# A change to a kernel

A Trainium2 kernel in Tile for eight cores. Each change is traced through the code before it is run; then its result is given, and at the end why.

## The inputs

From the reference program:

~~~python
D_MODEL = 1024
BATCH = 1
SEQ = 1024
DEPTH = 1
ATTN_HEADS = 8
ATTN_HEAD_DIM = 64
ATTN_V_DIM = 2 * ATTN_HEAD_DIM
ATTN_WIDTH = ATTN_HEADS * 2 * ATTN_HEAD_DIM
Q_BLOCK = 128
CONV_WIDTH = 512
CONV_K = 3
POOL_WINDOWS = (2, 4, 8, 16)
POOL_GROUP = 128
POOL_WIDTH = POOL_GROUP * len(POOL_WINDOWS)
N_BRANCH = 3
D_FF = -(-8 * D_MODEL // (3 * 256)) * 256
EPS = 1e-6
OFF_Q = 0
OFF_K = OFF_Q + ATTN_WIDTH
OFF_V = OFF_K + ATTN_WIDTH
OFF_CB = OFF_V + ATTN_WIDTH
OFF_CC = OFF_CB + CONV_WIDTH
OFF_CH = OFF_CC + CONV_WIDTH
OFF_POOL = OFF_CH + CONV_WIDTH
OFF_GATE = OFF_POOL + POOL_WIDTH
IN_COLS = OFF_GATE + N_BRANCH * D_MODEL
kernel_name = "hybrid_diffattn_conv_pool_gated"
_drawn_inputs = setup_float32
def setup_float32(seed: int = 0) -> dict:
    key = jax.random.key(0)
    ks = jax.random.split(key, 24)
    f32 = jnp.float32
    nrm = lambda k, shape, fan_in: jax.random.normal(k, shape, f32) * fan_in ** -0.5
    gain = lambda k, shape: 1.0 + 0.02 * jax.random.normal(k, shape, f32)
    L, D = DEPTH, D_MODEL
    return {
        "x": jax.random.normal(ks[0], (BATCH, SEQ, D), f32),
        "g_pre_mix": gain(ks[1], (L, D)),
        "w_in": nrm(ks[2], (L, D, IN_COLS), D),
        "b_gate": 0.02 * jax.random.normal(ks[3], (L, N_BRANCH * D), f32),
        "lambda_q1": 0.1 * jax.random.normal(ks[4], (L, ATTN_HEAD_DIM), f32),
        "lambda_k1": 0.1 * jax.random.normal(ks[5], (L, ATTN_HEAD_DIM), f32),
        "lambda_q2": 0.1 * jax.random.normal(ks[6], (L, ATTN_HEAD_DIM), f32),
        "lambda_k2": 0.1 * jax.random.normal(ks[7], (L, ATTN_HEAD_DIM), f32),
        "subln_g": gain(ks[8], (L, ATTN_V_DIM)),
        "w_attn_proj": nrm(ks[9], (L, ATTN_WIDTH, D), ATTN_WIDTH),
        "conv_w": nrm(ks[10], (L, CONV_K, CONV_WIDTH), CONV_K),
        "w_conv_proj": nrm(ks[11], (L, CONV_WIDTH, D), CONV_WIDTH),
        "pool_w": nrm(ks[12], (L, len(POOL_WINDOWS), POOL_GROUP, POOL_GROUP), POOL_GROUP),
        "pool_scale": 1.0 + 0.1 * jax.random.normal(ks[13], (L, POOL_WIDTH), f32),
        "w_pool_proj": nrm(ks[14], (L, POOL_WIDTH, D), POOL_WIDTH),
        "w_out": nrm(ks[15], (L, D, D), D),
        "g_post_mix": gain(ks[16], (L, D)),
        "g_pre_ffn": gain(ks[17], (L, D)),
        "w_gate_up": nrm(ks[18], (L, D, 2 * D_FF), D),
        "w_down": nrm(ks[19], (L, D_FF, D), D_FF),
        "g_post_ffn": gain(ks[20], (L, D)),
    }
def setup_float32(seed=0):
    import zlib
    import numpy as np
    out = dict(_drawn_inputs(seed))
    spreads = {}
    factors = {'b_gate': 8.0,
     'lambda_k1': 4.161,
     'lambda_q2': 4.429,
     'subln_g': 6.254,
     'g_post_mix': 3.472,
     'g_pre_ffn': 3.462,
     'g_post_ffn': 18.538,
     'pool_scale': 2.692}
    for name, (base, spread) in spreads.items():
        noise = np.random.default_rng([zlib.crc32(name.encode()), seed]).standard_normal(out[name].shape)
        drawn = base * np.exp(spread * noise) if base else spread * noise
        out[name] = __import__('jax').numpy.asarray(drawn.astype(out[name].dtype))
    for name, factor in factors.items():
        out[name] = (out[name] * factor).astype(out[name].dtype)
    return out
def setup_inputs():
    return {k: jnp.asarray(v).astype(jnp.bfloat16) for k, v in setup_float32(0).items()}
~~~

## The kernel

This version passes the check below.

~~~python
import numpy as np
from concourse import mybir
import concourse.bass as bass
from concourse.libnrt import PhysicalAddress, get_dma_mask_from_physical, logical_to_physical_core_id
BF = mybir.dt.bfloat16
F32 = mybir.dt.float32
AF = mybir.ActivationFunctionType
ALU = mybir.AluOpType
AX = mybir.AxisListType
ET = mybir.EngineType
G8 = [list(range(8))]
EPS = 1e-6
NEG = -30000.0
OFF_Q, OFF_K, OFF_V = 0, 1024, 2048
OFF_CB, OFF_CC, OFF_CH, OFF_POOL, OFF_GATE = 3072, 3584, 4096, 4608, 5120
DFF = 2816
KB = 1024
PIECES = ((0, 384), (384, 256), (640, 256), (896, 128))
def input_shard_spec():
    return {}
def _bands():
    bf = mybir.dt.np(BF)
    t = np.zeros((8, 128, 8, 128), np.float64)
    a = np.arange(128)
    dist = a[None, :] - a[:, None]
    for r in range(8):
        w = 2 ** (r // 2 + 1)
        t[r, :, 0] = dist == 1
        t[r, :, 1] = dist == 2
        t[r, :, 2] = dist + 128 == 1
        t[r, :, 3] = dist + 128 == 2
        t[r, :, 4] = ((dist >= 0) & (dist < w)) / w - (dist == 0)
        t[r, :, 5] = (dist + 128 < w) / w
        first = ((dist >= 0) & (dist < w)) / np.minimum(a + 1, w)[None, :] - (dist == 0)
        t[r, :, 6] = first.astype(bf).astype(np.float64)
        t[r, :, 7] = first - t[r, :, 6]
    return t.astype(bf)
def kernel(tc, ins, outs):
    nc = tc.nc
    out = outs[0]
    sync, act, dve, pool, pe = nc.sync, nc.scalar, nc.vector, nc.gpsimd, nc.tensor
    btab = nc.inline_tensor(_bands(), name="band_table")
    w_in = ins["w_in"][0]
    x_in = ins["x"][0]
    pid = sync.partition_id()
    with (
        tc.sbuf_pool(name="big", bufs=1) as big,
        tc.sbuf_pool(name="mix", bufs=1) as mix,
        tc.sbuf_pool(name="con", bufs=1) as con,
        tc.sbuf_pool(name="tmp", bufs=2) as tmp,
        tc.psum_pool(name="ps", bufs=1) as psp,
        tc.manual_schedule(),
    ):
        def bt(shape, dt, name, off):
            return big.tile(shape, dt, name=name, offset=off)
        def mt(shape, dt, name, off, **kw):
            return mix.tile(shape, dt, name=name, offset=off, **kw)
        def ps1(shape=(128, 512), dt=F32):
            return psp.tile(list(shape), dt, name="b1", tag="b1", bufs=4)
        def pso(dt=F32):
            return ps1((128, 128), dt)[:]
        def ps2():
            return psp.tile([128, 1024], F32, name="b2", tag="b2", bufs=2)
        xsh = [bt([128, 4, 1024], BF, f"xs{h}", 8 * h * KB) for h in range(2)]
        xs = lambda i: xsh[i // 4][:, i % 4, :]
        xT = bt([128, 8, 1024], BF, "xT", 16 * KB)
        wi = bt([128, 8, 1024], BF, "wi", 32 * KB)
        wap = bt([128, 8, 1024], BF, "wap", 48 * KB)
        wcp = bt([128, 4, 1024], BF, "wcp", 64 * KB)
        wpp = bt([128, 4, 1024], BF, "wpp", 72 * KB)
        wo = bt([128, 8, 1024], BF, "wo", 80 * KB)
        guf = [bt([128, 8, 2, 512], BF, f"gu{b}", (96 + 16 * b) * KB) for b in range(3)]
        T = 144
        def ld_x(i):
            sync.dma_start(out=xs(i), in_=x_in[i * 128:(i + 1) * 128, :])
        def ld_w(dst0, n, src0, mul):
            sync.dma_start(
                out=wi[:, :, dst0:dst0 + n],
                in_=w_in[:, bass.ds(pid * mul + src0, n)].rearrange("(k p) n -> p k n", p=128),
            )
        quad = con.tile([128, 128], F32, name="quad")
        rows = con.tile([32, 128], BF, name="rows")
        R_GPRE, R_GFFN, R_PSC, R_BG, R_SUB, R_LAM = 0, 8, 16, 20, 23, 24
        pool.memset(rows[:], 0.0)
        ident = con.tile([128, 128], BF, name="ident")
        maskn = con.tile([128, 128], BF, name="maskn")
        pool.memset(ident[:], 0.0)
        pool.affine_select(out=ident[:], in_=ident[:], compare_op=ALU.not_equal, fill=1.0,
                           base=0, pattern=[[-1, 128]], channel_multiplier=1)
        ones = con.tile([128, 128], F32, name="ones")
        pool.memset(ones[:], 1.0)
        pool.memset(maskn[:], 0.0)
        pool.affine_select(out=maskn[:], in_=maskn[:], compare_op=ALU.is_ge, fill=NEG,
                           base=0, pattern=[[-1, 128]], channel_multiplier=1)
        mhalf = con.tile([128, 1], F32, name="mhalf")
        pool.memset(mhalf[:], -0.5)
        epst = con.tile([128, 1], F32, name="epst")
        pool.memset(epst[:], EPS)
        pool.memset(quad[:], 0.0)
        for k in range(-3, 4):
            pool.affine_select(out=quad[:], in_=quad[:], compare_op=ALU.not_equal, fill=1.0,
                               base=32 * k, pattern=[[-1, 128]], channel_multiplier=1)
        def row(r, src, n=1, w=128):
            sync.dma_start(out=rows[r:r + n, 0:w], in_=src)
        vec = lambda nm: ins[nm][0].rearrange("(c p) -> c p", p=128)
        ld_x(0)
        row(R_GPRE, vec("g_pre_mix"), 8)
        for i in range(1, 4):
            ld_x(i)
        ld_w(0, 128, OFF_Q, 128)
        ld_w(128, 128, OFF_K, 128)
        row(R_SUB, ins["subln_g"][0:1, :])
        row(R_BG, ins["b_gate"][0][bass.ds(pid * 384, 384)].rearrange("(c p) -> c p", p=128), 3)
        ld_w(256, 128, OFF_V, 128)
        row(R_LAM, ins["lambda_q1"][0:1, :], 1, 64)
        row(R_LAM + 1, ins["lambda_k1"][0:1, :], 1, 64)
        ld_x(4)
        row(R_LAM + 2, ins["lambda_q2"][0:1, :], 1, 64)
        row(R_LAM + 3, ins["lambda_k2"][0:1, :], 1, 64)
        ld_x(5)
        row(R_PSC, vec("pool_scale"), 4)
        row(R_GFFN, vec("g_pre_ffn"), 8)
        ld_x(6)
        ld_x(7)
        ld_w(384, 64, OFF_CB, 64)
        ld_w(448, 64, OFF_POOL, 64)
        ld_w(512, 64, OFF_CC, 64)
        ld_w(576, 64, OFF_CH, 64)
        cwb = con.tile([128, 3, 64], BF, name="cwb")
        sync.dma_start(out=cwb[:], in_=ins["conv_w"][0:1, :, bass.ds(pid * 64, 64)].to_broadcast([128, 3, 64]))
        ld_w(640, 384, OFF_GATE, 384)
        bands = mt([128, 8, 128], BF, "bands", 23 * KB)
        sync.dma_start(out=bands[:], in_=btab[bass.ds(pid, 1), :, :, :].rearrange("o p a b -> (o p) a b"))
        xown = con.tile([128, 1024], BF, name="xown")
        gpm = con.tile([128, 1024], BF, name="gpm")
        gpf = con.tile([128, 256], BF, name="gpf")
        poolw = mt([128, 4, 128], BF, "poolw", 25 * KB)
        sync.dma_start(out=xown[:], in_=x_in[bass.ds(pid * 128, 128), :])
        sync.dma_start(out=poolw[:], in_=ins["pool_w"][0].rearrange("g c d -> c g d"))
        sync.dma_start(out=wcp[:], in_=ins["w_conv_proj"][0].rearrange("(k p) n -> p k n", p=128))
        sync.dma_start(out=wpp[:], in_=ins["w_pool_proj"][0].rearrange("(k p) n -> p k n", p=128))
        for nm_, t_ in (("w_attn_proj", wap), ("w_out", wo)):
            for hf_ in range(2):
                sync.dma_start(out=t_[:, hf_ * 4:(hf_ + 1) * 4, :],
                               in_=ins[nm_][0][hf_ * 512:(hf_ + 1) * 512, :].rearrange("(k p) n -> p k n", p=128))
        sync.dma_start(out=gpm[:], in_=ins["g_post_mix"][0:1, :].to_broadcast([128, 1024]))
        for q in range(4):
            sync.dma_start(out=gpf[q * 32:(q + 1) * 32, :], in_=ins["g_post_ffn"][0:1, q * 256:(q + 1) * 256].to_broadcast([32, 256]))
        wgu = ins["w_gate_up"][0]
        def ld_gu(t, b):
            n = min(512, DFF - b * 512)
            for u in range(2):
                sync.dma_start(out=t[:, :, u, :n],
                               in_=wgu[:, u * DFF + b * 512:u * DFF + b * 512 + n].rearrange("(k p) n -> p k n", p=128))
        for b in range(3):
            ld_gu(guf[b], b)
        def rstd_of(dst, ss):
            pool.tensor_scalar(out=dst, in0=ss, scalar1=EPS, scalar2=None, op0=ALU.add)
            pool.tensor_tensor(out=dst, in0=dst, in1=mhalf[:].to_broadcast(list(dst.shape)), op=ALU.pow)
        cols = con.tile([128, 32], F32, name="cols")
        gpre = cols[:, R_GPRE:R_GPRE + 8]
        gffn = cols[:, R_GFFN:R_GFFN + 8]
        psc = cols[:, R_PSC:R_PSC + 4]
        bgh = con.tile([128, 3], F32, name="bgh")
        subs = con.tile([128, 1], F32, name="subs")
        nlam = con.tile([128, 1], F32, name="nlam")
        gprec = con.tile([128, 8], F32, name="gprec")
        def warm(cnt):
            p = ps2()
            for n in range(cnt):
                pe.matmul(p[:, 0:128], ident[:], maskn[:], start=True, stop=True)
        def small_g():
            p = psp.tile([128, 2048], BF, name="b2", tag="b2", bufs=2)
            pe.transpose(p[:, 0:8], rows[0:8, :], ident[0:8, 0:8])
            dve.tensor_copy(out=gprec[:], in_=p[:, 0:8])
        lp = con.tile([64, 2], F32, name="lp")
        def small_rest():
            p = ps1((128, 32), BF)
            pe.transpose(p[:], rows[:], ident[0:32, 0:32])
            dve.tensor_copy(out=cols[:], in_=p[:])
            for j in range(2):
                pool.tensor_tensor(out=lp[:, j:j + 1], in0=cols[0:64, R_LAM + 2 * j:R_LAM + 2 * j + 1],
                                   in1=cols[0:64, R_LAM + 2 * j + 1:R_LAM + 2 * j + 2], op=ALU.mult)
        def small_lam():
            p = ps1((128, 2))
            pe.matmul(p[:], ones[0:64, :], lp[:], start=True, stop=True)
            lexp = con.tile([128, 2], F32, name="lexp")
            act.activation(out=lexp[:], in_=p[:], func=AF.Exp)
            dve.scalar_tensor_tensor(out=nlam[:], in0=lexp[:, 1:2], scalar=-0.2, in1=lexp[:, 0:1], op0=ALU.add, op1=ALU.subtract)
            dve.tensor_scalar(out=subs[:], in0=cols[:, R_SUB:R_SUB + 1], scalar1=0.8, scalar2=None, op0=ALU.mult)
            dve.tensor_scalar(out=bgh[:], in0=cols[:, R_BG:R_BG + 3], scalar1=0.5, scalar2=None, op0=ALU.mult)
        xss = con.tile([128, 8], F32, name="xss")
        xr = con.tile([128, 8], F32, name="xr")
        Rb = bt([128, 512], F32, "Rb", 4 * KB)
        dg = bt([128, 4, 128], F32, "dg", 6 * KB)
        def junk_of(eng, w=1024):
            n = "ja" if eng is act else "jd"
            return tmp.tile([128, 1024], BF, name=n, tag=n, bufs=1)[:, :w]
        def sq(i, eng):
            junk = junk_of(eng)
            if eng is act:
                act.activation(out=junk, in_=xs(i), func=AF.Square, scale=1.0 / 32, accum_out=xss[:, i:i + 1])
            else:
                dve.scalar_tensor_tensor(out=junk, in0=xs(i), scalar=1.0 / 1024, in1=xs(i),
                                         op0=ALU.mult, op1=ALU.mult, accum_out=xss[:, i:i + 1])
        def rs4(h):
            s = slice(4 * h, 4 * h + 4)
            rstd_of(xr[:, s], xss[:, s])
        def xfirst():
            pts = [ps1((128, 1024), BF) for _ in range(4)]
            for i in range(4):
                for c in range(8):
                    pe.transpose(pts[c // 2][:, (c % 2) * 512 + i * 128:(c % 2) * 512 + (i + 1) * 128], xs(i)[:, c * 128:(c + 1) * 128], ident[:])
                sq(i, dve if i % 2 else act)
            rs4(0)
            for c in (0, 4, 1, 5, 2, 6, 3, 7):
                src = pts[c // 2][:, (c % 2) * 512:(c % 2) * 512 + 512]
                if c < 4:
                    dve.tensor_scalar(out=xT[:, c, 0:512], in0=src, scalar1=gprec[:, c:c + 1], scalar2=None, op0=ALU.mult)
                else:
                    act.activation(out=xT[:, c, 0:512], in_=src, func=AF.Copy, scale=gprec[:, c:c + 1])
        def rmm():
            for i in range(4):
                dve.tensor_scalar(out=dg[:, i, :], in0=ident[:], scalar1=xr[:, i:i + 1], scalar2=None, op0=ALU.mult)
            p = ps1()
            for i in range(4):
                pe.matmul(p[:, i * 128:(i + 1) * 128], ones[:], dg[:, i, :], start=True, stop=True)
            act.copy(out=Rb[:], in_=p[:])
        def xnorm1():
            rs4(1)
        def xscale1():
            for i in range(4, 8):
                dve.tensor_scalar(out=xs(i), in0=xs(i), scalar1=xr[:, i:i + 1], scalar2=None, op0=ALU.mult)
        def xtrans1(c0, c1):
            for c in range(c0, c1, 2):
                pt = ps1((128, 1024), BF)
                for cc_ in range(2):
                    for j in range(4):
                        pe.transpose(pt[:, (4 * cc_ + j) * 128:(4 * cc_ + j + 1) * 128], xsh[1][:, j, (c + cc_) * 128:(c + cc_ + 1) * 128], ident[:])
                for cc_ in range(2):
                    d = xT[:, c + cc_, 512:1024]
                    sr = pt[:, cc_ * 512:(cc_ + 1) * 512]
                    if c % 4 == 0:
                        dve.tensor_scalar(out=d, in0=sr, scalar1=gprec[:, c + cc_:c + cc_ + 1], scalar2=None, op0=ALU.mult)
                    else:
                        act.activation(out=d, in_=sr, func=AF.Copy, scale=gprec[:, c + cc_:c + cc_ + 1])
        qT = bt([128, 1024], BF, "qT", (T + 0) * KB)
        kT = bt([128, 1024], BF, "kT", (T + 2) * KB)
        V = bt([128, 8, 128], BF, "V", (T + 4) * KB)
        def proj_T(col, h):
            p = ps1()
            for n, k in enumerate((0, 4, 1, 5, 2, 6, 3, 7)):
                pe.matmul(p[:], wi[:, k, col:col + 128], xT[:, k, h * 512:(h + 1) * 512], start=(n == 0), stop=(n == 7))
            return p
        def qk(h, col, dst):
            p = proj_T(col, h)
            d = dst[:, h * 512:(h + 1) * 512]
            if h == 0:
                return lambda: dve.scalar_tensor_tensor(out=d, in0=p[:], scalar=1.0 if col else 0.125, in1=Rb[:], op0=ALU.mult, op1=ALU.mult)
            if col:
                dve.tensor_copy(out=d, in_=p[:])
            else:
                act.activation(out=d, in_=p[:], func=AF.Copy, scale=0.125)
        def v_(h):
            p = ps1()
            for j in range(4):
                s = 4 * h + j
                for k in range(8):
                    pe.matmul(p[:, j * 128:(j + 1) * 128], xT[:, k, s * 128:(s + 1) * 128], wi[:, k, 256:384],
                              start=(k == 0), stop=(k == 7))
            if h:
                act.copy(out=V[:, 4:8, :], in_=p[:].rearrange("p (a b) -> p a b", a=4))
            else:
                for j in range(4):
                    act.activation(out=V[:, j, :], in_=p[:, j * 128:(j + 1) * 128], func=AF.Copy, scale=xr[:, j:j + 1])
        GP = bt([128, 8, 128], BF, "GP", 0)
        Uc = bt([128, 8, 64], F32, "Uc", 2 * KB)
        UW = bt([128, 3, 8, 64], BF, "UW", 8 * KB)
        cps = bt([128, 8, 128], BF, "cps", 11 * KB)
        def cp(h, b):
            p = ps1()
            for j in range(2):
                s = 4 * h + 2 * b + j
                for k in range(8):
                    pe.matmul(p[:, j * 256:(j + 1) * 256], xT[:, k, s * 128:(s + 1) * 128], wi[:, k, 384:640],
                              start=(k == 0), stop=(k == 7))
            hc = tmp.tile([128, 2, 64], F32, name="hc")
            s0 = 4 * h + 2 * b
            pv = p[:].rearrange("p (a b) -> p a b", a=2)
            if h:
                act.copy(out=GP[:, s0:s0 + 2, :], in_=pv[:, :, 0:128])
                act.copy(out=hc[:], in_=pv[:, :, 192:256])
                dve.tensor_tensor(out=Uc[:, s0:s0 + 2, :], in0=pv[:, :, 128:192], in1=hc[:], op=ALU.mult)
            else:
                for j in range(2):
                    r = xr[:, s0 + j:s0 + j + 1]
                    act.activation(out=GP[:, s0 + j, :], in_=pv[:, j, 0:128], func=AF.Copy, scale=r)
                    act.activation(out=hc[:, j, :], in_=pv[:, j, 192:256], func=AF.Copy, scale=r)
                for j in range(2):
                    r = xr[:, s0 + j:s0 + j + 1]
                    dve.scalar_tensor_tensor(out=Uc[:, s0 + j, :], in0=pv[:, j, 128:192], scalar=r, in1=hc[:, j, :],
                                             op0=ALU.mult, op1=ALU.mult)
        def taps():
            for j in range(3):
                pool.tensor_tensor(out=UW[:, j], in0=Uc[:], in1=cwb[:, j:j + 1, :].to_broadcast([128, 8, 64]), op=ALU.mult)
        def convpool():
            f = lambda t: t.rearrange("p a b -> p (a b)")
            p = ps1()
            pe.matmul(p[:], ident[:], f(UW[:, 2]), start=True, stop=False)
            pe.matmul(p[:], bands[:, 0, :], f(UW[:, 1]), start=False, stop=False)
            pe.matmul(p[:], bands[:, 1, :], f(UW[:, 0]), start=False, stop=False)
            pe.matmul(p[:, 64:], bands[:, 2, :], f(UW[:, 1, 0:7]), start=False, stop=False)
            pe.matmul(p[:, 64:], bands[:, 3, :], f(UW[:, 0, 0:7]), start=False, stop=True)
            dve.tensor_tensor(out=cps[:, :, 0:64], in0=p[:].rearrange("p (a b) -> p a b", a=8), in1=GP[:, :, 0:64], op=ALU.mult)
            p = ps1()
            pe.matmul(p[:, 0:64], bands[:, 6, :], GP[:, 0, 64:128], start=True, stop=False)
            pe.matmul(p[:, 0:64], bands[:, 7, :], GP[:, 0, 64:128], start=False, stop=True)
            p3 = p[:].rearrange("p (a b) -> p a b", a=8)
            pe.matmul(p3[:, 1:8, :], bands[:, 4, :], GP[:, 1:8, 64:128], start=True, stop=False)
            pe.matmul(p3[:, 1:8, :], bands[:, 5, :], GP[:, 0:7, 64:128], start=False, stop=True)
            act.copy(out=cps[:, :, 64:128], in_=p3)
        ats = bt([128, 8, 128], BF, "ats", (T + 14) * KB)
        atr = mt([128, 8, 128], BF, "atr", 13 * KB)
        cpr = mt([128, 2, 512], BF, "cpr", 15 * KB)
        gts = mt([128, 3, 8, 128], BF, "gts", 0)
        gtr = mt([128, 24, 128], BF, "gtr", 17 * KB)
        def gate(h, g):
            p = proj_T(640 + g * 128, h)
            t = tmp.tile([128, 512], F32, name="gt", tag="f32s", bufs=2)
            if h == 0:
                dve.tensor_tensor(out=t[:], in0=p[:], in1=Rb[:], op=ALU.mult)
            act.activation(out=t[:], in_=p[:] if h else t[:], func=AF.Tanh, scale=0.5, bias=bgh[:, g:g + 1])
            fins.append(lambda: dve.tensor_scalar(out=gts[:, g, 4 * h:4 * h + 4, :].rearrange("p a b -> p (a b)"), in0=t[:],
                                                  scalar1=0.5, scalar2=0.5, op0=ALU.mult, op1=ALU.add))
        fins = []
        def fin():
            for f in fins:
                f()
            fins.clear()
        st_ = {}
        def S(i):
            W = (i + 1) * 128
            if i < 4:
                s = ps2()
                sc = [s[:, 0:W], s[:, 512:512 + W]]
            else:
                sc = [ps2()[:, 0:W] for _ in range(2)]
            for c in range(2):
                for n0 in range(0, W, 512):
                    n = min(512, W - n0)
                    pe.matmul(sc[c][:, n0:n0 + n], qT[c * 64:(c + 1) * 64, i * 128:W], kT[c * 64:(c + 1) * 64, n0:n0 + n],
                              start=True, stop=(n0 + n < W))
            for c in range(2):
                pe.matmul(sc[c][:, i * 128:W], ident[:], maskn[:], start=False, stop=True)
            nm = tmp.tile([128, 2], F32, name="nm")
            ll = tmp.tile([128, 2], F32, name="ll")
            if i < 4:
                dve.tensor_reduce(out=nm[:], in_=s[:].rearrange("p (c w) -> p c w", c=2)[:, :, 0:W], axis=AX.X, op=ALU.max, negate=True)
            Ps = []
            for c in range(2):
                if i >= 4:
                    dve.tensor_reduce(out=nm[:, c:c + 1], in_=sc[c], axis=AX.X, op=ALU.max, negate=True)
                P = big.tile([128, 1024], BF, name=f"P{c}", tag=f"P{c}", offset=(T + 6 + 4 * c) * KB, bufs=2)
                act.activation(out=P[:, :W], in_=sc[c], func=AF.Exp, bias=nm[:, c:c + 1], accum_out=ll[:, c:c + 1])
                Ps.append(P)
            st_[i] = (Ps, ll)
        def DD(i):
            Ps, ll = st_[i]
            W = (i + 1) * 128
            rr = tmp.tile([128, 1], F32, name="rr")
            dve.reciprocal(out=rr[:], in_=ll[:, 1:2])
            cf = tmp.tile([128, 1], F32, name="cf")
            dve.tensor_scalar(out=cf[:], in0=ll[:, 0:1], scalar1=rr[:], scalar2=nlam[:], op0=ALU.mult, op1=ALU.mult)
            dve.scalar_tensor_tensor(out=Ps[0][:, :W], in0=Ps[1][:, :W], scalar=cf[:], in1=Ps[0][:, :W], op0=ALU.mult, op1=ALU.add)
            le = tmp.tile([128, 1], F32, name="le", tag="le", bufs=4)
            pool.tensor_scalar(out=le[:], in0=ll[:, 0:1], scalar1=ll[:, 0:1], scalar2=EPS, op0=ALU.mult, op1=ALU.mult)
            st_[i] = (Ps[0], le)
        def PT(i):
            Pd, le = st_[i]
            PTt = mix.tile([128, 8, 128], BF, name="PT", tag="PT", offset=6 * KB, bufs=2)
            st_[i] = (PTt, le)
            p = ps1((128, 1024), BF)
            for j in range(i + 1):
                pe.transpose(p[:, j * 128:(j + 1) * 128], Pd[:, j * 128:(j + 1) * 128], ident[:])
            d = PTt[:].rearrange("p a b -> p (a b)")
            W = (i + 1) * 128
            if i in (2, 4, 5):
                act.copy(out=d[:, :W], in_=p[:, :W])
            else:
                dve.tensor_copy(out=d[:, :W], in_=p[:, :W])
        def PV(i):
            PTt, le = st_[i]
            o = pso()
            for j in range(i + 1):
                pe.matmul(o, PTt[:, j, :], V[:, j, :], start=(j == 0), stop=(j == i))
            oj = tmp.tile([128, 128], F32, name="oj")
            oc = tmp.tile([128, 128], F32, name="oc")
            dve.tensor_copy(out=oc[:], in_=o)
            os_ = tmp.tile([128, 1], F32, name="os")
            orr = tmp.tile([128, 1], F32, name="orr")
            act.activation(out=oj[:], in_=oc[:], func=AF.Square, scale=float(128 ** -0.5), accum_out=os_[:])
            pool.tensor_tensor(out=orr[:], in0=os_[:], in1=le[:], op=ALU.add)
            pool.tensor_tensor(out=orr[:], in0=orr[:], in1=mhalf[:], op=ALU.pow)
            st_[i] = (oc[:], orr)
        def yn(i):
            o, orr = st_[i]
            y = tmp.tile([128, 128], BF, name="y")
            dve.tensor_scalar(out=y[:], in0=o, scalar1=orr[:], scalar2=None, op0=ALU.mult)
            st_[i] = y
        def Y(i):
            yt = pso(BF)
            pe.transpose(yt, st_[i][:], ident[:])
            act.activation(out=ats[:, i, :], in_=yt, func=AF.Copy, scale=subs[:])
        st = con.tile([128, 16], F32, name="st")
        cc2 = mt([128, 4, 128], BF, "cc2", 10 * KB)
        pp2 = mt([128, 4, 128], BF, "pp2", 11 * KB)
        pq = mt([128, 4, 128], BF, "pq", 12 * KB)
        v3 = lambda t: t.rearrange("p (a b) -> p a b", b=128)
        m1 = mt([128, 1024], F32, "m1", 23 * KB)
        m2 = mt([128, 1024], F32, "m2", 0)
        mT = mt([128, 8, 128], BF, "mT", 4 * KB)
        def projD(wt, yt, nk, use, two=False, hs=(0, 1)):
            for h in hs:
                p = ps2()[:, 0:512] if two else ps1()
                for d in range(4):
                    for k in range(nk):
                        pe.matmul(p[:, d * 128:(d + 1) * 128], wt[:, k, (4 * h + d) * 128:(4 * h + d + 1) * 128], yt[:, k, :],
                                  start=(k == 0), stop=(k == nk - 1))
                use(h, p)
        def cptrans():
            for dst, lo in ((pp2, 64), (cc2, 0)):
                p = ps1((128, 512), BF)
                for j in range(4):
                    pe.transpose(p[:, j * 128:(j + 1) * 128], cpr[:, lo // 64, j * 128:(j + 1) * 128], ident[:])
                if lo:
                    act.copy(out=dst[:].rearrange("p a b -> p (a b)"), in_=p[:])
                else:
                    dve.tensor_copy(out=dst[:].rearrange("p a b -> p (a b)"), in_=p[:])
            p = ps1()
            for g in range(4):
                pe.matmul(p[:, g * 128:(g + 1) * 128], poolw[:, g, :], pp2[:, g, :], start=True, stop=True)
            dve.tensor_tensor(out=pq[:], in0=v3(p[:]), in1=psc.rearrange("p (a o) -> p a o", o=1).to_broadcast([128, 4, 128]), op=ALU.mult)
        def cproj(h):
            def use(h, p):
                dve.tensor_tensor(out=v3(m1[:])[:, 4 * h:4 * h + 4], in0=v3(p[:]), in1=gtr[:, 8 + 4 * h:12 + 4 * h, :], op=ALU.mult)
            projD(wcp, cc2, 4, use, hs=(h,))
        def pproj(h):
            def use(h, p):
                sl = slice(512 * h, 512 * h + 512)
                dve.tensor_tensor(out=v3(m2[:])[:, 4 * h:4 * h + 4], in0=v3(p[:]), in1=gtr[:, 16 + 4 * h:20 + 4 * h, :], op=ALU.mult)
                pool.tensor_tensor(out=m1[:, sl], in0=m1[:, sl], in1=m2[:, sl], op=ALU.add)
            projD(wpp, pq, 4, use, hs=(h,))
        with tc.collective(replica_groups=G8, shared_outs=[cpr[:], atr[:], gtr[:]], sems=3) as cc:
            warm(18)
            small_g()
            xfirst()
            fq = qk(0, 0, qT)
            rmm()
            sq(4, dve)
            sq(5, dve)
            fq()
            sq(6, act)
            qk(0, 128, kT)()
            sq(7, act)
            small_rest()
            v_(0)
            xnorm1()
            small_lam()
            S(0); xscale1(); S(1); DD(0)
            cp(0, 0); PT(0); xtrans1(0, 4); DD(1); cp(0, 1); PV(0)
            S(2); yn(0); xtrans1(4, 8); PT(1); DD(2); qk(1, 0, qT); Y(0); PV(1)
            act.activation(out=junk_of(act), in_=xown[:], func=AF.Square, scale=1.0 / 32, accum_out=st[:, 0:1])
            S(3); yn(1); qk(1, 128, kT); PT(2); DD(3); v_(1); Y(1); PV(2)
            S(7); yn(2); cp(1, 0); PT(3); cp(1, 1); taps(); DD(7); Y(2); PV(3)
            S(6); yn(3); gate(0, 0); PT(7); DD(6); fin(); convpool(); Y(3); PV(7)
            inc = cc.remote_dma_broadcast_einops(cpr[:].rearrange("p t (r c) -> p t r c", r=8), cps[:].rearrange("p s (t c) -> p s t c", t=2),
                                                 remote_sem=cc.sems[0], rearrange="R p S t c -> S p t R c")
            cc.wait_inc(cc.sems[0], inc, acquire=[cpr[:]])
            S(5); yn(7); gate(0, 1); PT(6); DD(5); gate(0, 2); Y(7); PV(6)
            S(4); yn(6); fin(); gate(1, 0); PT(5); DD(4); gate(1, 1); Y(6); PV(5)
            yn(5); fin(); PT(4); gate(1, 2); PV(4); Y(5); fin(); cptrans()
            inc = cc.remote_dma_broadcast_einops(gtr[:].rearrange("p (r g) c -> p r g c", g=3), gts[:], remote_sem=cc.sems[2], rearrange="R p g S c -> S p R g c")
            cc.wait_inc(cc.sems[2], inc, acquire=[gtr[:]])
            yn(4); Y(4)
            inc = cc.remote_dma_broadcast_einops(atr[:], ats[:], remote_sem=cc.sems[1], rearrange="R p S c -> S p R c")
            cc.wait_inc(cc.sems[1], inc, acquire=[atr[:]])
            cproj(0)
            cproj(1)
            pproj(0)
        gul = [bt([128, 8, 2, 512 if b < 2 else 256], BF, f"gu{3 + b}", 16 * b * KB) for b in range(3)]
        ld_gu(gul[0], 3)
        dve.tensor_copy(out=gul[1][0:1, 0, 0, 0:1], in_=atr[0:1, 0, 0:1])
        for b in range(1, 3):
            ld_gu(gul[b], 3 + b)
        gus = guf + gul
        wd = [bt([128, 4, 1024], BF, f"wd{k}", (48 + 8 * k) * KB) for k in (2, 3, 0, 1)]
        wd.append(bt([128, 4, 1024], BF, "wd4", 80 * KB))
        wd.append(bt([128, 2, 1024], BF, "wd5", 88 * KB))
        for k in range(6):
            n = 4 if k < 5 else 2
            sync.dma_start(out=wd[k][:], in_=ins["w_down"][0][k * 512:k * 512 + n * 128, :].rearrange("(k p) n -> p k n", p=128))
        def use(h, p):
            for q in range(2):
                g = slice(4 * h + 2 * q, 4 * h + 2 * q + 2)
                dve.tensor_tensor(out=v3(m2[:])[:, g], in0=v3(p)[:, 2 * q:2 * q + 2], in1=gtr[:, g, :], op=ALU.mult)
            for q in range(2):
                s = slice(512 * h + 256 * q, 512 * h + 256 * q + 256)
                g = slice(4 * h + 2 * q, 4 * h + 2 * q + 2)
                dve.tensor_tensor(out=mT[:, g, :].rearrange("p a b -> p (a b)"), in0=m1[:, s], in1=m2[:, s], op=ALU.add)
        projD(wap, atr, 8, use, True, hs=(0,))
        pproj(1)
        projD(wap, atr, 8, use, True, hs=(1,))
        mg = mt([128, 1024], BF, "mg", 10 * KB)
        hT = mt([128, 8, 128], BF, "hT", 8 * KB)
        sx = con.tile([128, 3, 4], F32, name="sx")
        sm = con.tile([128, 4], F32, name="sm")
        D2 = mt([128, 2, 128], BF, "D2", 6 * KB)
        for n, (lo, w) in enumerate(PIECES):
            s = slice(lo, lo + w)
            last = n == len(PIECES) - 1
            p = ps1()
            for k in range(8):
                pe.matmul(p[:, :w], mT[:, k, :], wo[:, k, s], start=(k == 0), stop=(k == 7))
            act.activation(out=junk_of(act, w), in_=p[:, :w], func=AF.Square, scale=1.0 / 32, accum_out=sx[:, 0, n:n + 1])
            if last:
                pool.tensor_tensor(out=st[:, 1:2], in0=sm[:, 0:1], in1=sx[:, 0, n:n + 1], op=ALU.add)
                pool.tensor_tensor(out=st[:, 2:3], in0=st[:, 1:2], in1=mhalf[:], op=ALU.pow)
            dve.tensor_tensor(out=mg[:, s], in0=p[:, :w], in1=gpm[:, s], op=ALU.mult)
            act.activation(out=junk_of(act, w), in_=mg[:, s], func=AF.Square, scale=1.0 / 32, accum_out=sx[:, 1, n:n + 1])
            dve.scalar_tensor_tensor(out=junk_of(dve, w), in0=mg[:, s], scalar=2.0 / 1024, in1=xown[:, s], op0=ALU.mult, op1=ALU.mult,
                                     accum_out=sx[:, 2, n:n + 1])
            if n == len(PIECES) - 2:
                pool.tensor_scalar(out=st[:, 0:1], in0=st[:, 0:1], scalar1=EPS, scalar2=None, op0=ALU.add)
                dve.tensor_reduce(out=sm[:, 0:3], in_=sx[:, :, 0:n + 1], axis=AX.X, op=ALU.add)
                pool.tensor_scalar(out=sm[:, 0:1], in0=sm[:, 0:1], scalar1=EPS, scalar2=None, op0=ALU.add)
        warm(20)
        r1 = st[:, 2:3]
        dve.reciprocal(out=st[:, 3:4], in_=st[:, 1:2])
        dve.tensor_tensor(out=sm[:, 1:3], in0=sm[:, 1:3], in1=sx[:, 1:3, len(PIECES) - 1], op=ALU.add)
        dve.tensor_scalar(out=st[:, 5:6], in0=sm[:, 1:2], scalar1=st[:, 3:4], scalar2=st[:, 0:1], op0=ALU.mult, op1=ALU.add)
        dve.tensor_scalar(out=st[:, 6:7], in0=sm[:, 2:3], scalar1=r1, scalar2=st[:, 5:6], op0=ALU.mult, op1=ALU.add)
        pool.tensor_tensor(out=st[:, 4:5], in0=st[:, 6:7], in1=mhalf[:], op=ALU.pow)
        r2 = st[:, 4:5]
        dve.tensor_scalar(out=D2[:, 0, :], in0=ident[:], scalar1=r2, scalar2=None, op0=ALU.mult)
        dve.tensor_scalar(out=D2[:, 1, :], in0=ident[:], scalar1=r2, scalar2=r1, op0=ALU.mult, op1=ALU.mult)
        for e in range(4):
            pt = ps1((128, 256))[:]
            c0 = 2 * e
            for j in range(2):
                c = slice((c0 + j) * 128, (c0 + j + 1) * 128)
                pe.matmul(pt[:, j * 128:(j + 1) * 128], xown[:, c], D2[:, 0, :], start=True, stop=False)
                pe.matmul(pt[:, j * 128:(j + 1) * 128], mg[:, c], D2[:, 1, :], start=False, stop=True)
            if e % 2:
                for j in range(2):
                    act.activation(out=hT[:, c0 + j, :], in_=pt[:, j * 128:(j + 1) * 128], func=AF.Copy, scale=gffn[:, c0 + j:c0 + j + 1])
            else:
                dve.tensor_tensor(out=hT[:, c0:c0 + 2, :], in0=v3(pt), op=ALU.mult,
                                  in1=gffn[:, c0:c0 + 2].rearrange("p (a o) -> p a o", o=1).to_broadcast([128, 2, 128]))
        xm4 = mt([128, 4, 256], F32, "xm4", 23 * KB)
        def resid(n):
            g, q = n // 4, n % 4
            gs, qs = slice(g * 32, (g + 1) * 32), slice(q * 256, (q + 1) * 256)
            dve.scalar_tensor_tensor(out=xm4[q * 32:(q + 1) * 32, g, :], in0=mg[gs, qs], scalar=r1[gs], in1=xown[gs, qs], op0=ALU.mult, op1=ALU.add)
        hf = mt([128, 22, 128], BF, "hf", 17 * KB)
        for b in range(6):
            nb = 4 if b < 5 else 2
            pgu = []
            for u in range(2):
                p = ps2() if u else ps1()
                for j in range(nb):
                    for k in range(8):
                        pe.matmul(p[:, j * 128:(j + 1) * 128], gus[b][:, k, u, j * 128:(j + 1) * 128], hT[:, k, :],
                                  start=(k == 0), stop=(k == 7))
                pgu.append(p)
            n = nb * 128
            t = tmp.tile([128, 512], F32, name="ft", tag="f32s", bufs=2)
            act.activation(out=t[:, :n], in_=pgu[0][:, :n], func=AF.Tanh, scale=0.5)
            t2 = tmp.tile([128, 512], F32, name="ft2", tag="f32s", bufs=2)
            dve.scalar_tensor_tensor(out=t2[:, :n], in0=t[:, :n], scalar=1.0, in1=pgu[0][:, :n], op0=ALU.add, op1=ALU.mult)
            dve.scalar_tensor_tensor(out=hf[:, 4 * b:4 * b + nb, :].rearrange("p a b -> p (a b)"), in0=t2[:, :n], scalar=0.5,
                                     in1=pgu[1][:, :n], op0=ALU.mult, op1=ALU.mult)
            for r in range(3 * b, min(16, 3 * b + 3)):
                resid(r)
        fg = mt([128, 4, 256], F32, "fg", 0)
        ob = mt([128, 4, 256], BF, "ob", 4 * KB)
        ss = con.tile([128, 8], F32, name="ss")
        oall = [bt([128, 8, 256], BF, f"oall{g}", (96 + 4 * g) * KB) for g in range(4)]
        oview = out[0].rearrange("(r g s) (q c) -> g q s r c", r=8, g=4, q=4)
        def norm_a(g):
            sg = ps2()
            pe.matmul(sg[:, 0:1], quad[:], ss[:, g:g + 1], start=True, stop=True)
            act.activation(out=ss[:, 4 + g:5 + g], in_=sg[:, 0:1], func=AF.Sqrt, bias=epst[:])
            dve.reciprocal(out=ss[:, 4 + g:5 + g], in_=ss[:, 4 + g:5 + g])
            dve.scalar_tensor_tensor(out=ob[:, g, :], in0=fg[:, g, :], scalar=ss[:, 4 + g:5 + g], in1=xm4[:, g, :], op0=ALU.mult, op1=ALU.add)
        def send(cc, g):
            for arm in tc.SwitchCoreId([ET.Pool, ET.SP], n=128):
                first = arm.logical - arm.logical % 8
                phys = [logical_to_physical_core_id(first + r, 0, trn_type="TRN2") for r in range(8)]
                masks = [get_dma_mask_from_physical(p, phys[0]) for p in phys]
                rank = arm.logical % 8
                root = PhysicalAddress.from_phys(phys[0])
                cc.remote_dma(oall[g][:, rank, :], ob[:, g, :], remote_sem=cc.sems[g],
                              pid=root.pnc, routing_id=root.rid, dma_engine_mask=masks[rank])
                if rank == 0:
                    cc.wait_inc(cc.sems[g], sum(bin(m).count("1") for m in masks), acquire=[oall[g][:]])
                    for q in range(4):
                        sync.dma_start(out=oview[g, q], in_=oall[g][q * 32:(q + 1) * 32, :, :])
        with tc.collective(replica_groups=G8, shared_outs=[o[:] for o in oall], sems=4) as cc:
            for g in range(4):
                p = ps1()
                for f in range(22):
                    for q in range(4):
                        pe.matmul(p[q * 32:(q + 1) * 32, 0:256], hf[:, f, g * 32:(g + 1) * 32], wd[f // 4][:, f % 4, q * 256:(q + 1) * 256],
                                  start=(f == 0), stop=(f == 21))
                    if g and f == 7:
                        norm_a(g - 1)
                        send(cc, g - 1)
                act.activation(out=junk_of(act, 256), in_=p[:, 0:256], func=AF.Square, scale=1.0 / 32, accum_out=ss[:, g:g + 1])
                dve.tensor_tensor(out=fg[:, g, :], in0=p[:, 0:256], in1=gpf[:], op=ALU.mult)
            norm_a(3)
            send(cc, 3)
~~~

## The check

Each version is built for the chip and then run in the instruction-level simulator with its race detector on. The run must end, and the outputs must be finite and agree with the reference within bounds. A version can fail by a data race, a semaphore race, a deadlock, NaN or inf, wrong values, a read of memory that it has not written, or a refusal by the build. The simulator fills memory that was never written with NaN and refuses most reads of bytes that still belong to an earlier tile. Tile gives a tile its slot at its first write; tiles of one tag take their slots in the order in which the code first writes them, while other ready work may be reordered; a deadlock over slots is found when the kernel is built.

## Change 1, to the kernel above

~~~diff
--- before.py
+++ after.py
@@ -165,8 +165,8 @@
         subs = con.tile([128, 1], F32, name="subs")
         nlam = con.tile([128, 1], F32, name="nlam")
         gprec = con.tile([128, 8], F32, name="gprec")
-        def warm(cnt):
-            p = ps2()
+        def warm(cnt, one=False):
+            p = ps1() if one else ps2()
             for n in range(cnt):
                 pe.matmul(p[:, 0:128], ident[:], maskn[:], start=True, stop=True)
         def small_g():
@@ -482,15 +482,15 @@
             inc = cc.remote_dma_broadcast_einops(gtr[:].rearrange("p (r g) c -> p r g c", g=3), gts[:], remote_sem=cc.sems[2], rearrange="R p g S c -> S p R g c")
             cc.wait_inc(cc.sems[2], inc, acquire=[gtr[:]])
             yn(4); Y(4)
+            gul = [bt([128, 8, 2, 512 if b < 2 else 256], BF, f"gu{3 + b}", 16 * b * KB) for b in range(3)]
+            act.copy(out=gul[0][0:1, 0, 0, 0:1], in_=ats[0:1, 4, 0:1])
             inc = cc.remote_dma_broadcast_einops(atr[:], ats[:], remote_sem=cc.sems[1], rearrange="R p S c -> S p R c")
             cc.wait_inc(cc.sems[1], inc, acquire=[atr[:]])
             cproj(0)
             cproj(1)
             pproj(0)
-        gul = [bt([128, 8, 2, 512 if b < 2 else 256], BF, f"gu{3 + b}", 16 * b * KB) for b in range(3)]
-        ld_gu(gul[0], 3)
-        dve.tensor_copy(out=gul[1][0:1, 0, 0, 0:1], in_=atr[0:1, 0, 0:1])
-        for b in range(1, 3):
+            pproj(1)
+        for b in range(3):
             ld_gu(gul[b], 3 + b)
         gus = guf + gul
         wd = [bt([128, 4, 1024], BF, f"wd{k}", (48 + 8 * k) * KB) for k in (2, 3, 0, 1)]
@@ -508,54 +508,80 @@
                 g = slice(4 * h + 2 * q, 4 * h + 2 * q + 2)
                 dve.tensor_tensor(out=mT[:, g, :].rearrange("p a b -> p (a b)"), in0=m1[:, s], in1=m2[:, s], op=ALU.add)
         projD(wap, atr, 8, use, True, hs=(0,))
-        pproj(1)
         projD(wap, atr, 8, use, True, hs=(1,))
         mg = mt([128, 1024], BF, "mg", 10 * KB)
         hT = mt([128, 8, 128], BF, "hT", 8 * KB)
         sx = con.tile([128, 3, 4], F32, name="sx")
         sm = con.tile([128, 4], F32, name="sm")
-        D2 = mt([128, 2, 128], BF, "D2", 6 * KB)
-        for n, (lo, w) in enumerate(PIECES):
+        D1 = mt([128, 128], BF, "D1", 6 * KB)
+        dr = mt([128, 128], F32, "dr", 6 * KB + 512)
+        R2 = mt([128, 128], F32, "R2", 7 * KB)
+        hTn = mt([128, 8, 128], BF, "hTn", 13 * KB)
+        NP = len(PIECES)
+        wops = [None] * NP
+        def wout(n, k0=0, k1=8):
+            lo, w = PIECES[n]
+            if k0 == 0:
+                wops[n] = ps1()
+            for k in range(k0, k1):
+                pe.matmul(wops[n][:, :w], mT[:, k, :], wo[:, k, lo:lo + w], start=(k == 0), stop=(k == 7))
+        def wsq(n):
+            lo, w = PIECES[n]
+            act.activation(out=junk_of(act, w), in_=wops[n][:, :w], func=AF.Square, scale=1.0 / 32, accum_out=sx[:, 0, n:n + 1])
+        def wmg(n):
+            lo, w = PIECES[n]
+            dve.tensor_tensor(out=mg[:, lo:lo + w], in0=wops[n][:, :w], in1=gpm[:, lo:lo + w], op=ALU.mult)
+        def wxg(n):
+            lo, w = PIECES[n]
             s = slice(lo, lo + w)
-            last = n == len(PIECES) - 1
-            p = ps1()
-            for k in range(8):
-                pe.matmul(p[:, :w], mT[:, k, :], wo[:, k, s], start=(k == 0), stop=(k == 7))
-            act.activation(out=junk_of(act, w), in_=p[:, :w], func=AF.Square, scale=1.0 / 32, accum_out=sx[:, 0, n:n + 1])
-            if last:
-                pool.tensor_tensor(out=st[:, 1:2], in0=sm[:, 0:1], in1=sx[:, 0, n:n + 1], op=ALU.add)
-                pool.tensor_tensor(out=st[:, 2:3], in0=st[:, 1:2], in1=mhalf[:], op=ALU.pow)
-            dve.tensor_tensor(out=mg[:, s], in0=p[:, :w], in1=gpm[:, s], op=ALU.mult)
-            act.activation(out=junk_of(act, w), in_=mg[:, s], func=AF.Square, scale=1.0 / 32, accum_out=sx[:, 1, n:n + 1])
             dve.scalar_tensor_tensor(out=junk_of(dve, w), in0=mg[:, s], scalar=2.0 / 1024, in1=xown[:, s], op0=ALU.mult, op1=ALU.mult,
                                      accum_out=sx[:, 2, n:n + 1])
-            if n == len(PIECES) - 2:
-                pool.tensor_scalar(out=st[:, 0:1], in0=st[:, 0:1], scalar1=EPS, scalar2=None, op0=ALU.add)
-                dve.tensor_reduce(out=sm[:, 0:3], in_=sx[:, :, 0:n + 1], axis=AX.X, op=ALU.add)
-                pool.tensor_scalar(out=sm[:, 0:1], in0=sm[:, 0:1], scalar1=EPS, scalar2=None, op0=ALU.add)
-        warm(20)
+        def wsm(n):
+            lo, w = PIECES[n]
+            act.activation(out=junk_of(act, w), in_=mg[:, lo:lo + w], func=AF.Square, scale=1.0 / 32, accum_out=sx[:, 1, n:n + 1])
+        pool.tensor_scalar(out=st[:, 0:1], in0=st[:, 0:1], scalar1=EPS, scalar2=None, op0=ALU.add)
+        wout(0, 0, 4)
+        wout(1, 0, 4)
+        wout(0, 4, 8)
+        wsq(0); wmg(0); wxg(0)
+        wout(1, 4, 8)
+        wsq(1); wmg(1); wsm(0); wxg(1)
+        wout(2)
+        wsq(2); wmg(2); wsm(1); wxg(2)
+        dve.tensor_reduce(out=sm[:, 0:1], in_=sx[:, 0, 0:3], axis=AX.X, op=ALU.add)
+        dve.tensor_scalar(out=sm[:, 0:1], in0=sm[:, 0:1], scalar1=EPS, scalar2=None, op0=ALU.add)
+        wout(3)
+        hps = [psp.tile([128, 1024], F32, name="b2", tag="b2", bufs=2) for _ in range(2)]
+        hp = lambda c: hps[c // 4][:, (c % 4) // 2 * 512 + (c % 2) * 128:(c % 4) // 2 * 512 + (c % 2) * 128 + 128]
+        for c in range(8):
+            pe.matmul(hp(c), xown[:, c * 128:(c + 1) * 128], ident[:], start=(c % 2 == 0), stop=False)
+        wsq(3)
+        pool.tensor_tensor(out=st[:, 1:2], in0=sm[:, 0:1], in1=sx[:, 0, 3:4], op=ALU.add)
+        pool.tensor_tensor(out=st[:, 2:3], in0=st[:, 1:2], in1=mhalf[:], op=ALU.pow)
         r1 = st[:, 2:3]
+        wmg(3)
+        wsm(2)
+        wxg(3)
+        warm(8, True)
+        dve.tensor_scalar(out=D1[:], in0=ident[:], scalar1=r1, scalar2=None, op0=ALU.mult)
+        for c in range(8):
+            pe.matmul(hp(c), mg[:, c * 128:(c + 1) * 128], D1[:], start=False, stop=(c % 2 == 1))
+        wsm(3)
+        for c in range(0, 8, 2):
+            pt = hps[c // 4][:, (c % 4) // 2 * 512:(c % 4) // 2 * 512 + 256]
+            if c % 4:
+                for j in range(2):
+                    act.activation(out=hT[:, c + j, :], in_=pt[:, j * 128:(j + 1) * 128], func=AF.Copy, scale=gffn[:, c + j:c + j + 1])
+            else:
+                dve.tensor_tensor(out=hT[:, c:c + 2, :], in0=v3(pt), op=ALU.mult,
+                                  in1=gffn[:, c:c + 2].rearrange("p (a o) -> p a o", o=1).to_broadcast([128, 2, 128]))
         dve.reciprocal(out=st[:, 3:4], in_=st[:, 1:2])
-        dve.tensor_tensor(out=sm[:, 1:3], in0=sm[:, 1:3], in1=sx[:, 1:3, len(PIECES) - 1], op=ALU.add)
+        dve.tensor_reduce(out=sm[:, 1:3], in_=sx[:, 1:3, :], axis=AX.X, op=ALU.add)
         dve.tensor_scalar(out=st[:, 5:6], in0=sm[:, 1:2], scalar1=st[:, 3:4], scalar2=st[:, 0:1], op0=ALU.mult, op1=ALU.add)
         dve.tensor_scalar(out=st[:, 6:7], in0=sm[:, 2:3], scalar1=r1, scalar2=st[:, 5:6], op0=ALU.mult, op1=ALU.add)
         pool.tensor_tensor(out=st[:, 4:5], in0=st[:, 6:7], in1=mhalf[:], op=ALU.pow)
         r2 = st[:, 4:5]
-        dve.tensor_scalar(out=D2[:, 0, :], in0=ident[:], scalar1=r2, scalar2=None, op0=ALU.mult)
-        dve.tensor_scalar(out=D2[:, 1, :], in0=ident[:], scalar1=r2, scalar2=r1, op0=ALU.mult, op1=ALU.mult)
-        for e in range(4):
-            pt = ps1((128, 256))[:]
-            c0 = 2 * e
-            for j in range(2):
-                c = slice((c0 + j) * 128, (c0 + j + 1) * 128)
-                pe.matmul(pt[:, j * 128:(j + 1) * 128], xown[:, c], D2[:, 0, :], start=True, stop=False)
-                pe.matmul(pt[:, j * 128:(j + 1) * 128], mg[:, c], D2[:, 1, :], start=False, stop=True)
-            if e % 2:
-                for j in range(2):
-                    act.activation(out=hT[:, c0 + j, :], in_=pt[:, j * 128:(j + 1) * 128], func=AF.Copy, scale=gffn[:, c0 + j:c0 + j + 1])
-            else:
-                dve.tensor_tensor(out=hT[:, c0:c0 + 2, :], in0=v3(pt), op=ALU.mult,
-                                  in1=gffn[:, c0:c0 + 2].rearrange("p (a o) -> p a o", o=1).to_broadcast([128, 2, 128]))
+        dve.tensor_scalar(out=dr[:], in0=ident[:], scalar1=r2, scalar2=None, op0=ALU.mult)
         xm4 = mt([128, 4, 256], F32, "xm4", 23 * KB)
         def resid(n):
             g, q = n // 4, n % 4
@@ -565,18 +591,31 @@
         for b in range(6):
             nb = 4 if b < 5 else 2
             pgu = []
+            rh = hTn if b else hT
             for u in range(2):
+                if b == 0 and u:
+                    p = ps1()
+                    pe.matmul(p[:, 0:128], ones[:], dr[:], start=True, stop=True)
+                    act.copy(out=R2[:], in_=p[:, 0:128])
+                    dve.tensor_tensor(out=hTn[:], in0=hT[:], in1=R2[:].rearrange("p (o b) -> p o b", o=1).to_broadcast([128, 8, 128]), op=ALU.mult)
                 p = ps2() if u else ps1()
                 for j in range(nb):
                     for k in range(8):
-                        pe.matmul(p[:, j * 128:(j + 1) * 128], gus[b][:, k, u, j * 128:(j + 1) * 128], hT[:, k, :],
+                        pe.matmul(p[:, j * 128:(j + 1) * 128], gus[b][:, k, u, j * 128:(j + 1) * 128], rh[:, k, :],
                                   start=(k == 0), stop=(k == 7))
                 pgu.append(p)
             n = nb * 128
             t = tmp.tile([128, 512], F32, name="ft", tag="f32s", bufs=2)
-            act.activation(out=t[:, :n], in_=pgu[0][:, :n], func=AF.Tanh, scale=0.5)
+            gin = pgu[0][:, :n]
+            if b == 0:
+                rb4 = R2[:].rearrange("p (o b) -> p o b", o=1).to_broadcast([128, 4, 128])
+                gin = mt([128, 512], F32, "g0", 0)[:]
+                dve.tensor_tensor(out=v3(gin), in0=v3(pgu[0][:, :n]), in1=rb4, op=ALU.mult)
+            act.activation(out=t[:, :n], in_=gin, func=AF.Tanh, scale=0.5)
             t2 = tmp.tile([128, 512], F32, name="ft2", tag="f32s", bufs=2)
-            dve.scalar_tensor_tensor(out=t2[:, :n], in0=t[:, :n], scalar=1.0, in1=pgu[0][:, :n], op0=ALU.add, op1=ALU.mult)
+            dve.scalar_tensor_tensor(out=t2[:, :n], in0=t[:, :n], scalar=1.0, in1=gin, op0=ALU.add, op1=ALU.mult)
+            if b == 0:
+                dve.tensor_tensor(out=v3(t2[:]), in0=v3(t2[:]), in1=rb4, op=ALU.mult)
             dve.scalar_tensor_tensor(out=hf[:, 4 * b:4 * b + nb, :].rearrange("p a b -> p (a b)"), in0=t2[:, :n], scalar=0.5,
                                      in1=pgu[1][:, :n], op0=ALU.mult, op1=ALU.mult)
             for r in range(3 * b, min(16, 3 * b + 3)):
~~~

### Trace

1. Hunks in order.
 - `warm` gains `one`, which takes tag b1 instead of b2.
 - `gul` tiles move into the first collective. `act.copy` writes one element of `gul[0]` from `ats`, replacing a DVE copy of `atr` into `gul[1]`.
 - `pproj(1)` moves ahead of both `projD(wap...)` calls.
 - The output projection becomes `wout/wsq/wmg/wxg/wsm`, with four b1 tiles in `wops`, `hps` holding both b2 slots, and new mix tiles `D1`, `dr`, `R2`, `hTn`.
 - `hT` is now left without r2. Block 0 of the FFN uses `hT` and scales afterwards with `R2`; later blocks use `hTn`.
 - New tile `g0` at mix offset 0.

2. `gul[0]` spans big bytes 0 to 16 KB. It covers `xs0`, `xs1`, `Rb` (4-6), `dg` (6-8), `GP`, `Uc`, `UW` and `cps` (11-13). Does the new ACT write meet live data? `Rb` is last read by `gate(0,2)`, and `UW` and `GP` by `convpool`, all earlier in the code. `cps` is last read by the remote send of `cpr`, issued several lines earlier. Tile makes a first write wait for the releases of the older overlapping tiles, and each release depends on all accessors, the send included. `pproj(0)` writes `m2` over `gts`, itself a remote source, inside the same collective, so a wait on a send there is already an ordinary event.

3. Could that wait close a cycle? The `cps` send needs `convpool` and the peers' readiness for `cpr`. It does not need this `act.copy`, nor the `ats` send that follows. `ats[0:1,4,0:1]` is written by `Y(4)` just before, also on ACT, and Tile orders that read-after-write. Later `ld_gu(gul[0],3)` overwrites the same element as a tracked WAW, and its u=0 part covers [0,0,0]. No cycle appears.

4. The removed copy made DVE wait for `atr` and held back `gul[1]`. `gul[1]` covers `xT` (16-32) and `gul[2]` covers `wi` (32-40). Both were last read by `gate(1,2)`, so their loads wait on those releases. The removed line carried timing, not data.

5. `pproj(1)`: it reads `pq`, `wpp` and `gtr`, all written and acquired earlier, and writes halves 1 of `m2` and `m1`. Half 1 of `m1` comes from `cproj(1)`. Then `use(0)` overwrites half 0 of `m2`, whose Pool reader in `pproj(0)` is tracked, and `use(1)` overwrites half 1 after the Pool add of `pproj(1)`. `mT` adds read `m1` after Pool. This closes.

6. Slots of b1: `wops[0]` and `wops[1]` open interleaved, in separate banks, with k 0-3 then 4-7, start only at k=0. `wops[2]` and `wops[3]` fill the four slots. `warm(8, True)` takes a fifth and waits for `wops[0]`, read by `wsq(0)` and `wmg(0)`, which wait for nothing later on PE. `pgu[0]` and the `R2` product then reuse slots of `wops[1]` and `wops[2]`, whose readers are also issued. b2: `hps` takes both slots after the two `use` tiles; the next `ps2()` is block 0, u=1, after all `hT` evacuations are in code. No slot deadlock.

7. Do the `hp` groups accumulate properly? c=0 goes to bank 0 columns 0-127 with start; c=1 to columns 128-255 without; c=2 to bank 1 column 512 with start; c=7 to the second tile's bank 1, column 640. The Trainium skill's PSUM page says that a `first_mm` matmul clears written-bits over the whole 2 KiB bank on the written quadrants, and that a matmul without it overwrites where the bit is clear. M is 128, so all quadrants are cleared. Thus c=1 overwrites stale content, and no later start touches the bank. The second pass has start=False for all c and adds `mg.T @ D1`. The idiom with disjoint columns is the one that page lists.

8. Reads: c=0 and c=4 go to DVE, c=2 and c=6 to ACT, each 256 columns of its own bank, so the two engines are on different banks, and the PE writes precede by dependency. `R2` lands in b1.

9. Statistics. `sm[:,0:1]` sums `sx[:,0,0:3]` after `wsq(0..2)` and adds EPS; Pool adds `sx[:,0,3]` and takes power -0.5, giving r1. `wsm` is called for 0, 1, 2, 3 and `wxg` for 0, 1, 2, 3, so `sx[:,1:3,:]` is wholly written before the reduce to `sm[:,1:3]`. `st[:,0:1]` gets EPS once, on Pool. `st[:,5:6]` and `st[:,6:7]` match the former formula. `xm4` still uses r1.

10. Algebra. `hT` is (xown + r1 mg) transposed times gffn. `ones.T @ dr` with dr = diag(r2) gives `R2[p,t] = r2[t]`, and tokens are the free dimension of `hT`, so `hTn` is the former `hT`. In block 0, gate and up both use `hT` because `rh` is fixed per b. `gin` multiplies by `R2`, tanh takes it, t2 = (t+1)·gin, then times `R2` for the up factor, then 0.5 and `pgu[1]`. Both r2 factors are present once each. The extra bf16 rounding in `hTn` is small.

11. Mix bytes: `D1` 6144-6400, `dr` 6656-7168, `R2` 7168-7680, `hT` 8192-10240, all on old `PT` slots. `hTn` 13-15 KB lies on `atr`; is `atr` still needed? Its last readers are the `projD(wap...)` matmuls, whose results feed `mT` and so `hTn`; the release orders it besides. `g0` 0-2 KB lies on `m2`, consumed by `mT`; `fg` comes after `g0`. `wd4` over `wo` still waits for every `wo` reader, and only the sync queue stalls meanwhile.

12. Queue order: the PE reaches the `R2` product after the u=0 matmuls; `dr` needs DVE, Pool and ACT `wsm(3)`, none of which waits for PE work after that product. Operands: no Pool instruction touches PSUM, and every DVE instruction has at most one PSUM tensor (`pgu[0]` with `R2`, `pgu[1]` with `t2`). The fp32 matmul has both operands fp32.

13. Nothing found stays open. The riskiest new access is `hp(c)` for odd c with start=False on a bank holding old data, closed by the even c's start in the same bank issued just before it. The forecast is a pass.

Verdict before the run: it passes the check (chance of passing: 86 in 100).

### Result

The version passed the check.

## Why change 1 passed

A near version deadlocked:

~~~text
concourse.bass_interp.DeadlockException: Deadlock detected!
Tile b2_1354 (needed by I-1355, InstMatmult from kernel.py::171) is waiting for a slot of tag 'b2' (without tag= or offset=, a tile's tag is its name) of pool 'ps' (bufs=2); all of that tag's slots are held by b2_1335, b2_1336.
If the tiles on a line above must be live at the same time, raise bufs= for their tag or give some of them another tag.
Core 0, ins I-1356, InstMatmult from kernel.py::171 deadlocked waiting for instruction I-1355, InstMatmult from kernel.py::171 to start in instruction I-1356
[cut]
~~~

From that version to this one:

~~~diff
--- before.py
+++ after.py
@@ -166,6 +166,6 @@
         nlam = con.tile([128, 1], F32, name="nlam")
         gprec = con.tile([128, 8], F32, name="gprec")
-        def warm(cnt):
-            p = ps2()
+        def warm(cnt, one=False):
+            p = ps1() if one else ps2()
             for n in range(cnt):
                 pe.matmul(p[:, 0:128], ident[:], maskn[:], start=True, stop=True)
@@ -563,5 +563,5 @@
         wsm(2)
         wxg(3)
-        warm(8)
+        warm(8, True)
         dve.tensor_scalar(out=D1[:], in0=ident[:], scalar1=r1, scalar2=None, op0=ALU.mult)
         for c in range(8):
~~~

The place most easily broken is the PSUM slot that `warm` takes while the `hps` tiles are half accumulated. `hps` fills both slots of tag b2 (`bufs=2`). Each tile is opened by the `xown` matmuls with `stop=False`, and is released only after the later `mg`/`D1` matmuls and the evacuations into `hT`. `warm` stands between those two passes on the tensor engine.

The near version called `warm(8)`, so `p = ps2()` asked for a third b2 tile. Its message says that b2_1354, needed by the matmul I-1355, waits for a slot while b2_1335 and b2_1336 hold all of them. Line 171 is the matmul in `warm`, and the two holders are the `hps` pair, the last b2 tiles first written before it. The matmuls that would finish them come after `warm` in the tensor engine's order, so neither side can move.

`p = ps1() if one else ps2()` with `warm(8, True)` takes a b1 slot instead. The fifth b1 tile replaces `wops[0]`, whose readers `wsq(0)` and `wmg(0)` stand earlier in the code and need nothing after `warm`.

The deciding rule comes from the message and the code: when all slots of a tag are held, a new tile of that tag waits until one of the holders is released. In the earlier kernel `warm(20)` on b2 was safe, because no unfinished b2 tile spanned it and the `xown`/`mg` sums went to b1.

On a chip. No chip run of this version is shown, and a pass in the simulator leaves that open.

The trace in hindsight. The forecast was right. Step 6 decided it: it counted four `wops` tiles in b1, both b2 slots held by `hps`, and put the fifth b1 tile behind readers that wait for nothing later on the tensor engine. Step 8 has one false phrase, "`R2` lands in b1": the product of `ones` and `dr` lands in b1, while `R2` is an SBUF tile of `mix` at 7168 to 7680, as step 11 says. The other recounted numbers hold, among them columns 512 and 640 in step 7 and the byte ranges in step 11. The pass settles the slot question, at the build, and, for the simulator, the accumulation with `start=False` on odd c and the wait of `gul[0]` on the `cps` send. No step rested on left-out lines.

To carry over. When a change keeps PSUM tiles open across other tensor-engine work, count the slots of their tag and check that every tile first written in between uses a slot whose earlier readers and writers neither come after it on that engine nor wait for anything that does.
